# Output-projection start-up: earlier prefetch of the second pair of w_out slabs, and the residual reload consumed in two stages

A Trainium2 kernel in raw Bass, reviewed for correctness before it was run.

## The reference

~~~python
import math
import jax, jax.numpy as jnp
from jax import lax
import numpy as np
D_MODEL = 2048
BATCH = 1
SEQ = 512
DEPTH = 1
DEC_BATCH = 8
DEC_SEQ = 1
PAST_LEN = 512
PAGE_SIZE = 128
ATTN_WIDTH = D_MODEL // 2
POOL_WIDTH = D_MODEL - ATTN_WIDTH
N_HEADS = 8
HEAD_DIM = ATTN_WIDTH // N_HEADS // 2
N_QK_HEADS = 2 * N_HEADS
V_DIM = 2 * HEAD_DIM
POOL_WINDOWS = (2, 4, 8, 16)
N_POOL_GROUPS = len(POOL_WINDOWS)
POOL_GROUP = POOL_WIDTH // N_POOL_GROUPS
POOL_STATE = max(POOL_WINDOWS) - 1
PROJ_WIDTH = 3 * ATTN_WIDTH + POOL_WIDTH
D_FF = -(-(8 * D_MODEL) // (3 * 256)) * 256
PLE_DIM = 256
ROPE_THETA = 10000.0
Q_BLOCK = 128
EPS = 1e-6
kernel_name = "hybrid_diffattn_multiscale_pool_decoder_step"
def rmsnorm(x, g):
    xf = x.astype(jnp.float32)
    y = xf * lax.rsqrt(jnp.mean(xf * xf, axis=-1, keepdims=True) + EPS)
    return (y * g.astype(jnp.float32)).astype(x.dtype)
def rope(x, pos):
    half = HEAD_DIM // 2
    inv = ROPE_THETA ** (-jnp.arange(half, dtype=jnp.float32) / half)
    ang = pos.astype(jnp.float32)[:, None] * inv[None, :]
    cos = jnp.cos(ang)[:, None, :]
    sin = jnp.sin(ang)[:, None, :]
    xf = x.astype(jnp.float32)
    x1, x2 = xf[..., :half], xf[..., half:]
    return jnp.concatenate([x1 * cos - x2 * sin, x2 * cos + x1 * sin], axis=-1).astype(x.dtype)
def diff_lambda(lq1, lk1, lq2, lk2, lam_init):
    f = jnp.float32
    return (jnp.exp(jnp.sum(lq1.astype(f) * lk1.astype(f)))
            - jnp.exp(jnp.sum(lq2.astype(f) * lk2.astype(f))) + lam_init)
def prompt_diff_attention(q, k, v, lam):
    B, S = q.shape[0], q.shape[1]
    nb = S // Q_BLOCK
    scale = HEAD_DIM ** -0.5
    qb = q.reshape(B, nb, Q_BLOCK, N_HEADS, 2, HEAD_DIM).swapaxes(0, 1)
    kpos = jnp.arange(S)
    def one_block(args):
        qi, bi = args
        s = jnp.einsum('bqhcd,bkhcd->bhcqk', qi, k, preferred_element_type=jnp.float32) * scale
        qpos = bi * Q_BLOCK + jnp.arange(Q_BLOCK)
        mask = kpos[None, :] <= qpos[:, None]
        a = jax.nn.softmax(jnp.where(mask, s, -jnp.inf), axis=-1)
        w = a[:, :, 0] - lam * a[:, :, 1]
        o = jnp.einsum('bhqk,bkhe->bqhe', w.astype(v.dtype), v, preferred_element_type=jnp.float32)
        return o.astype(v.dtype)
    o = lax.map(one_block, (qb, jnp.arange(nb)))
    return o.swapaxes(0, 1).reshape(B, S, N_HEADS, V_DIM)
def sample_diff_attention(q, k_new, v_new, k_past, v_past, lam):
    DS = q.shape[1]
    P = k_past.shape[1]
    scale = HEAD_DIM ** -0.5
    s_past = jnp.einsum('bqhcd,bkhcd->bhcqk', q, k_past, preferred_element_type=jnp.float32) * scale
    s_new = jnp.einsum('bqhcd,bkhcd->bhcqk', q, k_new, preferred_element_type=jnp.float32) * scale
    causal = jnp.arange(DS)[None, :] <= jnp.arange(DS)[:, None]
    s = jnp.concatenate([s_past, jnp.where(causal, s_new, -jnp.inf)], axis=-1)
    a = jax.nn.softmax(s, axis=-1)
    w = (a[:, :, 0] - lam * a[:, :, 1]).astype(v_new.dtype)
    o = (jnp.einsum('bhqk,bkhe->bqhe', w[..., :P], v_past, preferred_element_type=jnp.float32)
         + jnp.einsum('bhqk,bkhe->bqhe', w[..., P:], v_new, preferred_element_type=jnp.float32))
    return o.astype(v_new.dtype)
def pool_mixer(u, prefix, pos0, w_pool, pool_scale):
    B, S, C = u.shape
    ext = jnp.concatenate([prefix, u], axis=1)
    cs = jnp.cumsum(ext.astype(jnp.float32), axis=1)
    cs = jnp.concatenate([jnp.zeros((B, 1, C), jnp.float32), cs], axis=1)
    L = POOL_STATE + 1
    pos = pos0 + jnp.arange(S)
    outs = []
    for g, win in enumerate(POOL_WINDOWS):
        sl = slice(g * POOL_GROUP, (g + 1) * POOL_GROUP)
        wsum = cs[:, L:L + S, sl] - cs[:, L - win:L - win + S, sl]
        cnt = jnp.minimum(pos + 1, win).astype(jnp.float32)[None, :, None]
        pooled = wsum / cnt - u[..., sl].astype(jnp.float32)
        outs.append(jnp.einsum('bsc,cd->bsd', pooled.astype(u.dtype), w_pool[g]))
    out = jnp.concatenate(outs, axis=-1) * pool_scale
    return out, ext[:, -POOL_STATE:]
def run_layer(h, p_i, pos0, pool_prefix, attend, lam_init,
              g_mix, w_in, w_out, lq1, lk1, lq2, lk2, g_sub, w_pool, pool_scale,
              g_ffn, w_gate_up, w_down, g_ple, w_ple_gate, w_ple_proj):
    B, S, _ = h.shape
    xn = rmsnorm(h, g_mix)
    proj = xn @ w_in
    q, k, v, u = jnp.split(proj, [ATTN_WIDTH, 2 * ATTN_WIDTH, 3 * ATTN_WIDTH], axis=-1)
    pos = pos0 + jnp.arange(S)
    q = rope(q.reshape(B, S, N_QK_HEADS, HEAD_DIM), pos)
    k = rope(k.reshape(B, S, N_QK_HEADS, HEAD_DIM), pos)
    v = v.reshape(B, S, N_HEADS, V_DIM)
    lam = diff_lambda(lq1, lk1, lq2, lk2, lam_init)
    o = attend(q.reshape(B, S, N_HEADS, 2, HEAD_DIM), k.reshape(B, S, N_HEADS, 2, HEAD_DIM), v, lam)
    o = (rmsnorm(o, g_sub) * (1.0 - lam_init)).reshape(B, S, ATTN_WIDTH)
    pool_out, pool_state = pool_mixer(u, pool_prefix, pos0, w_pool, pool_scale)
    h = h + jnp.concatenate([o, pool_out], axis=-1) @ w_out
    gate, up = jnp.split(rmsnorm(h, g_ffn) @ w_gate_up, 2, axis=-1)
    h = h + (jax.nn.silu(gate) * up) @ w_down
    h = h + jax.nn.sigmoid(rmsnorm(h, g_ple) @ w_ple_gate) * (p_i @ w_ple_proj)
    return h, k, v, pool_state
def setup_inputs(seed: int = 0) -> dict:
    key = jax.random.key(seed)
    ks = jax.random.split(key, 32)
    f = jnp.float32
    n_pages = PAST_LEN // PAGE_SIZE
    n_used = DEC_BATCH * n_pages
    n_pool = n_used + n_used // 4
    nrm = lambda i, shape, s: jax.random.normal(ks[i], shape, f) * s
    page_table = jax.random.permutation(ks[7], n_pool)[:n_used].reshape(DEC_BATCH, n_pages).astype(jnp.int32)
    return {
        "x_prompt": nrm(0, (BATCH, SEQ, D_MODEL), 1.0),
        "x_sample": nrm(1, (DEC_BATCH, DEC_SEQ, D_MODEL), 1.0),
        "p_prompt": nrm(2, (DEPTH, BATCH, SEQ, PLE_DIM), 1.0),
        "p_sample": nrm(3, (DEPTH, DEC_BATCH, DEC_SEQ, PLE_DIM), 1.0),
        "cache_k": nrm(4, (DEPTH, n_pool, PAGE_SIZE, N_QK_HEADS, HEAD_DIM), 1.0),
        "cache_v": nrm(5, (DEPTH, n_pool, PAGE_SIZE, N_HEADS, V_DIM), 1.0),
        "state_pool": nrm(6, (DEPTH, DEC_BATCH, POOL_STATE, POOL_WIDTH), 1.0),
        "page_table": page_table,
        "g_mix": 1.0 + nrm(8, (DEPTH, D_MODEL), 0.02),
        "w_in": nrm(9, (DEPTH, D_MODEL, PROJ_WIDTH), D_MODEL ** -0.5),
        "w_out": nrm(10, (DEPTH, D_MODEL, D_MODEL), D_MODEL ** -0.5),
        "lambda_q1": nrm(11, (DEPTH, HEAD_DIM), 0.1),
        "lambda_k1": nrm(12, (DEPTH, HEAD_DIM), 0.1),
        "lambda_q2": nrm(13, (DEPTH, HEAD_DIM), 0.1),
        "lambda_k2": nrm(14, (DEPTH, HEAD_DIM), 0.1),
        "g_sub": 1.0 + nrm(15, (DEPTH, V_DIM), 0.02),
        "w_pool": nrm(16, (DEPTH, N_POOL_GROUPS, POOL_GROUP, POOL_GROUP), POOL_GROUP ** -0.5),
        "pool_scale": 1.0 + nrm(17, (DEPTH, POOL_WIDTH), 0.02),
        "g_ffn": 1.0 + nrm(18, (DEPTH, D_MODEL), 0.02),
        "w_gate_up": nrm(19, (DEPTH, D_MODEL, 2 * D_FF), D_MODEL ** -0.5),
        "w_down": nrm(20, (DEPTH, D_FF, D_MODEL), D_FF ** -0.5),
        "g_ple": 1.0 + nrm(21, (DEPTH, D_MODEL), 0.02),
        "w_ple_gate": nrm(22, (DEPTH, D_MODEL, D_MODEL), D_MODEL ** -0.5),
        "w_ple_proj": nrm(23, (DEPTH, PLE_DIM, D_MODEL), PLE_DIM ** -0.5),
        "g_final": 1.0 + nrm(24, (D_MODEL,), 0.02),
    }
def reference(x_prompt, x_sample, p_prompt, p_sample, cache_k, cache_v, state_pool, page_table,
              g_mix, w_in, w_out, lambda_q1, lambda_k1, lambda_q2, lambda_k2, g_sub, w_pool, pool_scale,
              g_ffn, w_gate_up, w_down, g_ple, w_ple_gate, w_ple_proj, g_final):
    n_dec = x_sample.shape[0]
    past_len = page_table.shape[1] * cache_k.shape[2]
    hp, hs = x_prompt, x_sample
    kp_l, vp_l, pp_l, ks_l, vs_l, ps_l = [], [], [], [], [], []
    for li in range(DEPTH):
        lam_init = 0.8 - 0.6 * math.exp(-0.3 * li)
        params = (g_mix[li], w_in[li], w_out[li], lambda_q1[li], lambda_k1[li], lambda_q2[li],
                  lambda_k2[li], g_sub[li], w_pool[li], pool_scale[li], g_ffn[li], w_gate_up[li],
                  w_down[li], g_ple[li], w_ple_gate[li], w_ple_proj[li])
        prefix0 = jnp.zeros((hp.shape[0], POOL_STATE, POOL_WIDTH), hp.dtype)
        hp, k_p, v_p, pool_p = run_layer(hp, p_prompt[li], 0, prefix0, prompt_diff_attention,
                                         lam_init, *params)
        k_past = cache_k[li][page_table].reshape(n_dec, past_len, N_HEADS, 2, HEAD_DIM)
        v_past = cache_v[li][page_table].reshape(n_dec, past_len, N_HEADS, V_DIM)
        attend_s = lambda q, k, v, lam, kp=k_past, vp=v_past: sample_diff_attention(q, k, v, kp, vp, lam)
        hs, k_s, v_s, pool_s = run_layer(hs, p_sample[li], past_len, state_pool[li], attend_s,
                                         lam_init, *params)
        kp_l.append(k_p); vp_l.append(v_p); pp_l.append(pool_p)
        ks_l.append(k_s); vs_l.append(v_s); ps_l.append(pool_s)
    y_prompt = rmsnorm(hp, g_final)
    y_sample = rmsnorm(hs, g_final)
    return (y_prompt, y_sample, jnp.stack(kp_l), jnp.stack(vp_l), jnp.stack(pp_l),
            jnp.stack(ks_l), jnp.stack(vs_l), jnp.stack(ps_l))
_drawn_inputs = setup_inputs
def setup_inputs(seed=0):
    import zlib
    import numpy as np
    out = dict(_drawn_inputs(seed))
    spreads = {}
    factors = {'g_mix': 2.839,
     'lambda_k2': 3.322,
     'g_sub': 6.166,
     'pool_scale': 5.886,
     'g_ffn': 4.995,
     'g_ple': 8.0,
     'g_final': 2.827}
    for name, (base, spread) in spreads.items():
        noise = np.random.default_rng([zlib.crc32(name.encode()), seed]).standard_normal(out[name].shape)
        drawn = base * np.exp(spread * noise) if base else spread * noise
        out[name] = __import__('jax').numpy.asarray(drawn.astype(out[name].dtype))
    for name, factor in factors.items():
        out[name] = (out[name] * factor).astype(out[name].dtype)
    return out
~~~

## The kernel before

This version passed the check below.

Parts that the change does not touch are left out, as marked.

~~~python
from contextlib import ExitStack
import numpy as np
import concourse.bass as bass
from concourse import mybir
ALU = mybir.AluOpType
ACT = mybir.ActivationFunctionType
AX = mybir.AxisListType
F32 = mybir.dt.float32
F32R = mybir.dt.float32r
I32 = mybir.dt.int32
ds = bass.ds
P = 128
D = 2048
SEQ = 512
NB = 8
T = SEQ + NB
HT = T // 2
KD = D // P
NH = 8
HD = 64
AW = NH * P
PW = D - AW
PT = PW // P
WINDOWS = (2, 4, 8, 16)
PS = max(WINDOWS) - 1
DFF = 5632
PLE = 256
PAST = 512
PAGE = 128
NPG = PAST // PAGE
EPS = 1e-6
LAM0 = 0.8 - 0.6
SCALE = HD ** -0.5
BIG = 1e30
SL = 16 * P
CH = 4
NCH = DFF // P // CH
OUT_N = 4 * NH
FFN_N = OUT_N + KD
FFN_STEP = 3 * CH
PLE_N = FFN_N + NCH * FFN_STEP
SLABS = PLE_N + KD
MIXED = PT - 2
OUT_T = 4 * NH + MIXED
FFN_T = OUT_T + KD
FFN_TSTEP = 2 * CH + KD
PLE_T = FFN_T + NCH * FFN_TSTEP
C_ID, C_MASK, C_ONE, C_INV = 0, 128, 256, 384
C_WIN = C_INV + PT * 16
C_SEL = C_WIN + PT * 4
C_PAIR = C_SEL + len(WINDOWS) * NB
C_SGN = C_PAIR + NH
C_EPS = C_SGN + 2
C_SELX = C_EPS + 1
C_ALL = C_SELX + 2 * NH
V_MIX, V_FFN, V_PLE, V_FINAL, V_POOL, V_SUB = 0, 16, 32, 48, 64, 72
V_ALL = 73
LEAD = 6
# ... lines 59 to 68 left out
MAILS = [(name, g) for g in range(NH) for name in
         (("v", "k", "t0", "s", "w", "pv0", "t1", "pv1", "t2", "x", "t3", "o") if g < NH - 1 else
          ("v", "k", "t0", "s", "new", "w", "pv0", "t1", "pv1", "t2", "x", "t3", "coef", "norm", "o"))]
MAIL = {key: i for i, key in enumerate(MAILS)}
# ... lines 73 to 103 left out
class Steps:
# ... lines 105 to 115 left out
    def loop(self, start, end, per):
        outer = self.base + self.k
        with self.eng.Fori(start, end) as i:
            self.base, self.k = outer + (i - start) * per, 0
            yield i
# ... lines 121 to 126 left out
def layer(nc, x_prompt, x_sample, p_prompt, p_sample, cache_k, cache_v, state_pool, page_table,
# ... lines 128 to 130 left out
    q_rows = nc.dram_tensor("q_rows", (NB, AW), F32, kind="Internal").ap()
    h_spill = nc.dram_tensor("h_spill", (P, KD * T), F32, kind="Internal").ap()
# ... lines 133 to 141 left out
    with ExitStack() as ctx:
        def sb(name, shape, dt=F32, where=ctx):
            return where.enter_context(nc.sbuf_tensor(name, shape, dt))
        def ps(name, shape):
            return ctx.enter_context(nc.psum_tensor(name, shape, F32))
        def sem(name):
            return ctx.enter_context(nc.semaphore(name))
# ... lines 149 to 155 left out
        C = sb("constants", [P, C_ALL])
# ... lines 157 to 159 left out
        keys = sb("key_pages", [P, NPG, AW])
        with ExitStack() as early:
            k_now = sb("k_now", [P, T], where=early)
            q_now = sb("q_now", [P, T], where=early)
# ... lines 164 to 254 left out
        names = """
            w_low_done o_high_done o_low_done onew_low setup_landed gains_landed rope_landed x_turned state_landed misc_stored
            h_spilled x_low dotted mail_ready naturals_stored h_loaded
            pooled_low p_landed wp_landed p_copied wp_low nat_stored v_stored y_stored acc_free
            acc_ready pool_summed stats_ready setup_turned x_copied gains_ready
# ... lines 260 to 268 left out
        S = {n: sem(n) for n in names}
        raw_landed = [sem(f"raw_landed{i}") for i in range(2)]
        x_landed = [sem(f"x_landed{i}") for i in range(4)]
        k_landed = [sem(f"k_page_landed{i}") for i in range(NPG)]
        v_landed = [sem(f"v_page_landed{i}") for i in range(NPG)]
        block = ctx.enter_context(nc.Block())
        def src_in(c):
            return w_in_v[:, :, c * P:(c + 1) * P]
        @block.sync
        def _(sp):
            def load(slab, src, first=False):
                if not first:
                    sp.wait_ge(S["w_low_done"], slab.index - 1)
                k = src.shape[1]
                sp.dma_start(raw[slab.slot][:, :].rearrange("p (k n) -> p k n", k=k), src)\
                    .then_inc(raw_landed[slab.slot], 16)
            def load_pages(b, pages, source, landed, free=()):
                numbers = [sp.value_load(pt_sb[0:1, ds(b * NPG + g, 1)], min_val=0,
                                         max_val=cache_k.shape[1] - 1) for g in range(NPG)]
                if free:
                    sp.wait_ge(*free)
                for g, page in enumerate(numbers):
                    sp.dma_start(pages[:, g, :], source[ds(page, 1), :, :].rearrange("a t n -> t (a n)"))\
                        .then_inc(landed[g], 16)
            xp = x_prompt[0].rearrange("(b p) n -> p b n", p=P)
            sp.dma_start(C[:, :], const).then_inc(S["setup_landed"], 16)
            sp.dma_start(xs_nat, x_sample.rearrange("b s n -> (b s) n")).then_inc(S["setup_landed"], 16)
            sp.dma_start(x_nat[0], xp[:, :, 0:512]).then_inc(x_landed[0], 16)
            for v, at, n in ((g_mix[0], V_MIX, 16), (g_ffn[0], V_FFN, 16), (g_ple[0], V_PLE, 16),
                             (g_final, V_FINAL, 16), (pool_scale[0], V_POOL, 8), (g_sub[0], V_SUB, 1)):
                sp.dma_start(vec_nat[at:at + n, :], v.rearrange("(k p) -> k p", p=P))\
                    .then_inc(S["gains_landed"], 16)
            for i, v in enumerate((lq1, lk1, lq2, lk2)):
                sp.dma_start(lam_in[:, i, :], v).then_inc(S["gains_landed"], 16)
            sp.dma_start(pt_sb[:, :], page_table.rearrange("b n -> (b n)").rearrange("(a n) -> a n", a=1))\
                .then_inc(S["gains_landed"], 16)
            sp.dma_start(x_nat[1], xp[:, :, 512:1024]).then_inc(x_landed[1], 16)
            load(Slab(0), src_in(0), first=True)
            sp.dma_start(x_nat[2], xp[:, :, 1024:1536]).then_inc(x_landed[2], 16)
            load(Slab(1), src_in(1), first=True)
            sp.dma_start(q_now[:, :], rope[:, 0, :]).then_inc(S["rope_landed"], 16)
            sp.dma_start(nat[:, :], rope[:, 1, :]).then_inc(S["rope_landed"], 16)
            sp.wait_ge(S["x_turned"], 4)
            sp.dma_start(x_nat[0], xp[:, :, 1536:2048]).then_inc(x_landed[3], 16)
            sp.wait_ge(S["x_turned"], 8)
            sp.dma_start(region[0:NB * PS, 2048:2048 + PW], state_pool[0].rearrange("b s n -> (b s) n"))\
                .then_inc(S["state_landed"], 16)
            sp.dma_start(pool_sample[0, :, 0:PS - 1, :], state_pool[0, :, 1:PS, :])\
                .then_inc(S["misc_stored"], 16)
            sp.wait_ge(S["gains_landed"], 16 * 11)
            for h in range(2, NH):
                load(Slab(h), src_in(h))
            def load_k(h):
                load(Slab(k_slab(h)), src_in(NH + h))
            def load_v(h):
                load(Slab(v_slab(h)), src_in(2 * NH + h))
            def load_u(h):
                load(Slab(u_slab(h)), src_in(3 * NH + h))
            def load_query(b):
                sp.dma_start(qb, q_rows[b:b + 1, :].to_broadcast([P, AW])).then_inc(S["qb_landed"], 16)
            def load_mix(g):
                sp.dma_start(w_mix[g // 3].rearrange("p (k n) -> p k n", k=2), w_pool_v[g]).then_inc(S["mix_landed"], 16)
            load_pages(0, keys, k_pages, k_landed)
            load_k(0)
            load_v(0)
            load_mix(0)
            sp.wait_ge(S["h_spilled"], 16)
            sp.wait_ge(S["x_low"], KD)
            sp.wait_ge(S["squared"], KD)
            load_pages(0, pages_v, v_pages, v_landed)
            sp.wait_ge(S["q_stored"], 16)
            load_query(0)
            load_u(0)
            load_k(1)
            sp.wait_ge(S["multiplied"], NPG)
            load_query(1)
            load_pages(1, keys, k_pages, k_landed, (S["dotted"], NPG))
            load_v(1)
            def segment(g):
                load_u(g + 1)
                load_pages(g + 1, pages_v, v_pages, v_landed, (S["mail_ready"], MAIL["x", g] + 1))
                if g < NH - 2:
                    load_k(g + 2)
                    sp.wait_ge(S["multiplied"], NPG * (g + 2))
                    load_query(g + 2)
                    load_pages(g + 2, keys, k_pages, k_landed, (S["dotted"], NPG * (g + 2)))
                    load_v(g + 2)
                if g in (2, 4):
                    sp.wait_ge(S["acc_ready"], pool_turn(g - 1) + 1)
                    load_mix(g // 2)
            for g in range(NH - 1):
                segment(g)
            sp.wait_ge(S["dotted"], NPG * NB)
            load_mix(3)
            load(Slab(OUT_N), w_out_v[:, :, 0:P])
            def src_out(m):
                return w_out_v[:, :, ds(m * P, P)]
            load(Slab(OUT_N + 1), src_out(1))
            sp.wait_ge(S["o_squared"], NH)
            for a in range(2):
                sp.dma_start(late[:, a * KD * T // 2:(a + 1) * KD * T // 2],
                             h_spill[:, a * KD * T // 2:(a + 1) * KD * T // 2]).then_inc(S["h_loaded"], 16)
            sp.wait_ge(S["onew_low"], 1)
            sp.wait_ge(S["pooled_low"], PT)
            sp.dma_start(p_nat, p_prompt[0, 0].rearrange("(b p) n -> p b n", p=P)).then_inc(S["p_landed"], 16)
            sp.dma_start(ps_nat, p_sample[0].rearrange("b s n -> (b s) n")).then_inc(S["p_landed"], 16)
            with sp.Fori(1, KD // 2) as j:
                load(Slab(OUT_N, j), src_out(2 * j))
                load(Slab(OUT_N + 1, j), src_out(2 * j + 1))
            with sp.Fori(0, NCH) as c:
                with sp.Fori(0, CH) as j:
                    for s in (0, 1):
                        load(Slab(FFN_N + s, c * (FFN_STEP // 2) + j),
                             w_gu_v[:, :, ds(s * DFF + (c * CH + j) * P, P)])
                with sp.Fori(0, CH // 2) as i:
                    for s in (0, 1):
                        load(Slab(FFN_N + 2 * CH + s, c * (FFN_STEP // 2) + i),
                             w_dn_v[:, ds(c * CH, CH), ds((2 * i + s) * 4 * P, 4 * P)])
            def load_wp(j):
                sp.dma_start(wp_raw.rearrange("p (k n) -> p k n", k=2), w_pp_v[:, :, ds(j * 2 * P, 2 * P)])\
                    .then_inc(S["wp_landed"], 16)
            sp.wait_ge(S["p_copied"], 1)
            load_wp(0)
            with sp.Fori(0, KD // 2 - 1) as j:
                for s in (0, 1):
                    load(Slab(PLE_N + s, j), w_pg_v[:, :, ds((2 * j + s) * P, P)])
                sp.wait_ge(S["wp_low"], j + 1)
                load_wp(j + 1)
            for m in (KD - 2, KD - 1):
                load(Slab(PLE_N + m), w_pg_v[:, :, m * P:(m + 1) * P])
            sp.wait_ge(S["misc_stored"], 16)
            sp.wait_ge(S["naturals_stored"], 16 * 4)
            sp.wait_ge(S["nat_stored"], 16 * NH)
            sp.wait_ge(S["v_stored"], 16 * NH)
            sp.wait_ge(S["y_stored"], 16 * 5)
        @block.tensor
        def _(pe):
            def mm(o, l, r, start=True, stop=True):
                return pe.matmul(o, l, r, start=start, stop=stop)
            def product(pair, w_high, w_low, x_high, x_low, first, last):
                for n, (w, x) in enumerate(((w_high, x_high), (w_high, x_low), (w_low, x_high))):
                    for a in (0, 1):
                        ins = mm(pair[:, a, 0:HT], w, x[:, a * HT:(a + 1) * HT],
                                 start=first and n == 0, stop=last and n == 2)
                return ins
            def begin(slab, t, first=False):
                pe.wait_ge(S["w_low_done"], slab.index + 1)
                if not first:
                    pe.wait_ge(S["acc_free"], t - 1)
            def part_of(slab, pair, t, ks, waits=None):
                for k in ks:
                    if waits:
                        waits(k)
                    ins = product(pair, wh[slab.slot][:, k * P:(k + 1) * P],
                                  wl[slab.slot][:, k * P:(k + 1) * P],
                                  xh[:, k, :], xl[:, k, :], k == 0, k == KD - 1)
                    if k == KD - 1:
                        ins.then_inc(S["acc_ready"], 1)
                return ins
            def whole(slab, pair, t, waits=None, first=False):
                begin(slab, t, first)
                part_of(slab, pair, t, range(KD), waits)
            def stats(phase):
                pe.wait_ge(S["pool_summed"], KD * (phase + 1))
                for a in (0, 1):
                    ins = mm(sc[:, a, 0:HT], ones, sum_sq[:, a * HT:(a + 1) * HT])
                ins.then_inc(S["stats_ready"], 1)
            pe.wait_ge(S["setup_landed"], 32)
            for k in range(KD):
                ins = pe.transpose(mbank[:, k * NB:(k + 1) * NB], xs_nat[:, k * P:(k + 1) * P], ident[0:NB, 0:NB])
            ins.then_inc(S["setup_turned"], 1)
            pe.wait_ge(S["gains_landed"], 16 * 11)
            pe.transpose(obank[:, 0:V_ALL], vec_nat, ident[0:V_ALL, 0:V_ALL]).then_inc(S["setup_turned"], 1)
            for k in range(KD):
                if k % 4 == 0:
                    pe.wait_ge(x_landed[k // 4], 16)
                if k >= 2:
                    pe.wait_ge(S["x_copied"], k - 1)
                for b in range(4):
                    ins = pe.transpose(sc[:, k % 2, b * P:(b + 1) * P],
                                       x_nat[k // 4 % 3][:, b, k % 4 * P:(k % 4 + 1) * P], ident)
                ins.then_inc(S["x_turned"], 1)
            pe.wait_ge(S["state_landed"], 16)
            pe.wait_ge(S["gains_ready"], 1)
            for t in range(PT):
                g = t * len(WINDOWS) // PT
                ins = mm(obank[:, t * NB:(t + 1) * NB], region[0:NB * PS, 2048 + t * P:2048 + (t + 1) * P],
                         C[0:NB * PS, C_SEL + g * NB:C_SEL + (g + 1) * NB])
            ins.then_inc(S["state_summed"], 1)
            pe.wait_ge(S["state_ready"], 1)
            pe.wait_ge(S["lam_ready"], 1)
            mm(obank[:, 0:1], ones[0:1, :], lam_d).then_inc(S["neglam_summed"], 1)
            def x_waits(base):
                return lambda k: pe.wait_ge(S["x_low"], base + k + 1)
            def dense(i, n):
                slab = Slab(i)
                if n == 0:
                    begin(slab, turn(i), i < 2)
                ins = part_of(slab, acc[turn(i) % 2], turn(i), (2 * n, 2 * n + 1), x_waits(0) if i == 0 else None)
                if i == u_slab(NH - 1) and n == KD // 4 - 1:
                    ins.then_inc(S["x_read"], 1)
            for n in range(KD // 2):
# ... lines 471 to 655 left out
            def out_first(m, k):
                slab = Slab(OUT_N + m)
                w_high, w_low = (w[slab.slot][:, k * P:(k + 1) * P] for w in (wh, wl))
                pe.wait_ge(S["o_low_done"], k + 1)
# ... lines 660 to 662 left out
            def out_second(m, k):
                slab = Slab(OUT_N + m)
                w_high, w_low = (w[slab.slot][:, k * P:(k + 1) * P] for w in (wh, wl))
                mm(acc[m][:, 1, 0:HT], w_high, xh[:, k, HT:T], start=False, stop=False)
                mm(acc[m][:, 1, 0:HT], w_high, xl[:, k, HT:T], start=False, stop=False)
                mm(acc[m][:, 1, 0:HT], w_low, xh[:, k, HT:T], start=False, stop=False)
            def out_both(m, k):
                slab = Slab(OUT_N + m)
                w_high, w_low = (w[slab.slot][:, k * P:(k + 1) * P] for w in (wh, wl))
                for n, (w, x) in enumerate(((w_high, xh), (w_high, xl), (w_low, xh))):
# ... lines 673 to 680 left out
            def last_fill(i):
                if i < 8:
                    dense(u_slab(NH - 1), i)
                elif i == 8:
                    begin(Slab(OUT_N), OUT_T)
                    for k in range(4):
                        out_first(0, k)
# ... lines 688 to 692 left out
                elif i == 13:
                    begin(Slab(OUT_N + 1), OUT_T + 1)
                    for k in range(4):
                        out_first(1, k)
# ... lines 697 to 724 left out
            def out_pair(j):
                whole(Slab(OUT_N, j), acc[0], OUT_T + 2 * j)
                whole(Slab(OUT_N + 1, j), acc[1], OUT_T + 1 + 2 * j)
            whole(Slab(OUT_N, 1), acc[0], OUT_T + 2)
            natural(0, k_new, NB)
            whole(Slab(OUT_N + 1, 1), acc[1], OUT_T + 3)
            natural(1, v_new, NB)
            whole(Slab(OUT_N, 2), acc[0], OUT_T + 4)
            natural(2, u_new, 23)
            whole(Slab(OUT_N + 1, 2), acc[1], OUT_T + 5)
            pe.wait_ge(S["p_landed"], 32)
            pe.wait_ge(S["naturals_copied"], 3)
# ... lines 737 to 741 left out
            ins.then_inc(S["p_turned"], 1)
            with pe.Fori(3, KD // 2) as j:
                out_pair(j)
            def gate_up(c, j):
# ... lines 746 to 780 left out
            first_two(Slab(FFN_N), Slab(FFN_N + 1), FFN_T, 1)
            with pe.Fori(1, CH) as j:
                gate_up(0, j)
            for i in range(CH // 2):
                down(0, i)
            with pe.Fori(1, NCH) as c:
                with pe.Fori(0, CH) as j:
                    gate_up(c, j)
                for i in range(CH // 2):
# ... lines 790 to 821 left out
            turn_y(0, 0)
            with pe.Fori(1, KD // 2) as j:
                ple(j)
            turn_y(KD - 1, 1)
# ... lines 826 to 831 left out
        def _(act):
            A = Steps(act, S["act_step"])
# ... lines 834 to 985 left out
            def last_fill(i):
                if i == 0:
                    high_in(OUT_N)
                elif i == 1:
                    o_high(*range(NH - 1))
                elif i == 2:
                    pooled_high(0, 1)
                elif i == 3:
                    pooled_high(2, 3)
                    high_in(OUT_N + 1)
                elif i == 4:
                    pooled_high(4, 5)
# ... lines 998 to 1017 left out
            def out_step(j, i, more=True):
                if more:
                    after(OUT_T + i + 2 * j, Slab(OUT_N + i + 2, j))
                act.wait_ge(S["acc_free"], OUT_T + i + 2 * j + 1)
                square(1, 2 * j + i, i)
# ... lines 1023 to 1043 left out
            out_step(2, 1)
            with act.Fori(3, KD // 2 - 1) as j:
                out_step(j, 0)
                out_step(j, 1)
# ... lines 1048 to 1068 left out
            def chunk(c, last=False):
                with act.Fori(0, CH) as j:
                    gate_up(c, j)
                for i in range(CH // 2):
                    down(c, i, last)
            with act.Fori(0, NCH - 1) as c:
                chunk(c)
            chunk(NCH - 1, last=True)
# ... lines 1077 to 1085 left out
            def ple(j, more=True):
                for s in (0, 1):
# ... lines 1088 to 1103 left out
                    act.activation(h_all[:, ds(m, 1), 0:SEQ], mbank[:, :].rearrange("p (a n) -> p a n", a=1),
                                   ACT.Copy).then_inc(S["y_taken"], 1)
            with act.Fori(0, KD // 2 - 1) as j:
                ple(j)
            ple(KD // 2 - 1, more=False)
# ... lines 1109 to 1127 left out
        def _(dve):
            V = Steps(dve, S["dve_step"])
# ... lines 1130 to 1333 left out
                dve.wait_ge(S["pooled_high"], t + 1)
                stt(out=halves(xl[:, NH + t, :]), in0=pair[:, :, 0:HT], scalar=gains[:, V_POOL + t:V_POOL + t + 1],
                    in1=halves(xh[:, NH + t, :].bitcast(F32)), op0=ALU.mult,
                    op1=ALU.subtract).then_inc(S["pooled_low"], 1)
            def o_low(*ks):
                for k in ks:
                    dve.wait_ge(S["o_high_done"], k + 1)
                    tt(xl[:, k, 0:SEQ], q_all[:, k, 0:SEQ], xh[:, k, 0:SEQ].bitcast(F32), ALU.subtract).then_inc(S["o_low_done"], 1)
            def new_products():
                pn = prod_new.rearrange("p (b h c) -> p h b c", b=NB, c=2)
                V.wait()
                V.step(tt(pn[0:HD, :, :, 0], q_new[0:HD], k_new[0:HD], ALU.mult))
                tt(pn[HD:P, :, :, 1], q_new[HD:P], k_new[HD:P], ALU.mult).then_inc(S["new_products"], 1)
            def take_new_scores():
                dve.wait_ge(S["mail_ready"], MAIL["new", NH - 1] + 1)
                V.says(dve.tensor_copy(s_new, mbank[0:16, 0:NB]), S["mail_free"], MAIL["new", NH - 1] + 1)
                V.wait()
                V.step(tt(min_all, min_past, s_new, ALU.min))
                V.wait()
                tt(shift[:, 0:NB], min_all, min_past, ALU.subtract).then_inc(S["deltas"], 1)
                tt(shift[:, NB:2 * NB], min_all, s_new, ALU.subtract).then_inc(S["deltas"], 1)
            def coefs():
                dve.wait_ge(S["deltas_exped"], 1)
                V.step(tt(sum_all, sum_past, shift[:, 0:NB], ALU.mult))
                V.wait()
                V.step(tt(sum_all, sum_all, shift[:, NB:2 * NB], ALU.add))
                V.wait()
                V.step(dve.reciprocal(share, sum_all))
                V.wait()
                V.step(ts(share, share, sgnlam, None, ALU.mult))
                V.wait()
                V.step(tt(shift.rearrange("p (a b) -> p a b", a=2), shift.rearrange("p (a b) -> p a b", a=2),
                          share.rearrange("p (a b) -> p a b", a=1).to_broadcast([16, 2, NB]), ALU.mult))
                V.wait()
                tt(coef_past.rearrange("p (b r) -> p b r", b=NB),
                   ident[0:16, 0:16].rearrange("p (a r) -> p a r", a=1).to_broadcast([16, NB, 16]),
                   shift[:, 0:NB].rearrange("p (b a) -> p b a", a=1).to_broadcast([16, NB, 16]),
                   ALU.mult).then_inc(S["coefs"], 1)
                tt(coef_new.rearrange("p (b h) -> p b h", b=NB),
                   C[0:16, C_PAIR:C_PAIR + NH].rearrange("p (a h) -> p a h", a=1).to_broadcast([16, NB, NH]),
                   shift[:, NB:2 * NB].rearrange("p (b a) -> p b a", a=1).to_broadcast([16, NB, NH]),
                   ALU.mult).then_inc(S["coefs"], 1)
            def add_new():
                dve.wait_ge(S["mail_free"], MAIL["x", NH - 1] + 1)
                dve.wait_ge(S["mail_ready"], MAIL["coef", NH - 1] + 1)
                V.step(tt(prod_new, o_past, mbank[:, 0:P], ALU.mult))
                V.says(tt(new_terms.rearrange("p (b h) -> p b h", b=NB), v_new.rearrange("p h b -> p b h"),
                          mbank[:, P:P + NB * NH].rearrange("p (b h) -> p b h", b=NB), ALU.mult),
                       S["mail_free"], MAIL["coef", NH - 1] + 1)
                V.wait()
                both = prod_new.rearrange("p (n c) -> p n c", c=2)
                V.step(tt(past_terms, both[:, :, 0], both[:, :, 1], ALU.add))
                V.wait()
                V.step(tt(o_new, past_terms, new_terms, ALU.add))
                V.wait()
                tt(v_squares[:, 0:64], o_new, o_new, ALU.mult).then_inc(S["onew_squared"], 1)
            def scale_new():
                dve.wait_ge(S["mail_free"], MAIL["norm", NH - 1] + 1)
                V.step(dve.reciprocal(v_squares[:, 0:64], v_squares[:, 64:128]))
                V.wait()
                stt(out=q_all[:, :, SEQ:T], in0=o_new.rearrange("p (b h) -> p h b", b=NB), scalar=gsub,
                    in1=v_squares[:, 0:64].rearrange("p (b h) -> p h b", b=NB), op0=ALU.mult,
                    op1=ALU.mult).then_inc(S["onew_scaled"], 1)
            def last_fill(i):
                if i == 0:
                    new_products()
                elif i == 1:
                    take_new_scores()
                    low(Slab(OUT_N))
                elif i == 2:
                    o_low(*range(NH - 1))
                elif i == 3:
                    pooled_low(0, 1)
                elif i == 4:
                    pooled_low(2, 3)
                elif i == 5:
                    low(Slab(OUT_N + 1))
                    pooled_low(4, 5)
                elif i == 6:
                    coefs()
                elif i == 7:
                    add_new()
                elif i == 8:
                    mixed_low(MIXED, sc)
                    scale_new()
                    dve.wait_ge(S["onew_high"], 1)
                    tt(xl[:, 0:NH, SEQ:T], q_all[:, :, SEQ:T], xh[:, 0:NH, SEQ:T].bitcast(F32),
                       ALU.subtract).then_inc(S["onew_low"], 1)
                    o_low(NH - 1)
                    mixed_low(MIXED + 1, sc)
            segment(NH - 1, last_fill)
            def add_h(t, pair, m):
                dve.wait_ge(S["acc_ready"], t + 1)
                tile = halves(h_all[:, ds(m, 1), :].rearrange("p a t -> p (a t)"))
                tt(tile, pair[:, :, 0:HT], tile, ALU.add).then_inc(S["acc_free"], 1)
            dve.wait_ge(S["h_loaded"], 32)
            def out_step(j, s, more=True):
                add_h(OUT_T + s + 2 * j, acc[s], 2 * j + s)
                if more:
                    low(Slab(OUT_N + s + 2, j))
            def norm_low(phase, gain, slab):
                for k in range(KD):
                    if k == LEAD:
                        low(slab)
                    if k == LEAD + 3:
                        invert_root(phase)
                    norm_split(phase, gain, KD * phase, k)
                V.wait()
            for j in (0, 1, 2):
                out_step(j, 0)
                out_step(j, 1)
            dve.wait_ge(S["p_turned"], 1)
            V.step(dve.tensor_copy(p_turn[:, 0, 0:SEQ], mbank[:, :]))
            V.step(dve.tensor_copy(p_turn[:, 1, 0:SEQ], obank[:, :]))
            dve.tensor_copy(p_turn[:, :, SEQ:T], sc[:, 0, 0:2 * NB].rearrange("p (k b) -> p k b", k=2)).then_inc(S["p_copied"], 1)
            with dve.Fori(3, KD // 2 - 1) as j:
                out_step(j, 0)
                out_step(j, 1)
            out_step(KD // 2 - 1, 0)
            out_step(KD // 2 - 1, 1, more=False)
            norm_low(1, V_FFN, Slab(FFN_N + 1))
            LAST = CH - 1
            def gate_up(c, j):
                t = FFN_T + c * FFN_TSTEP + 2 * j
                number = c * CH + j
                dve.wait_ge(S["acc_ready"], t + 1)
                V.says(tt(halves(gate_row[0]), acc[0][:, :, 0:HT], halves(rstd[:, :]), ALU.mult), S["acc_free"], t + 1)
                low(Slab(FFN_N + 2, c * (FFN_STEP // 2) + j))
                dve.wait_ge(S["acc_ready"], t + 2)
                V.says(tt(halves(up_row), acc[1][:, :, 0:HT], halves(rstd[:, :]), ALU.mult), S["acc_free"], t + 2)
                V.wait()
                dve.wait_ge(S["silued"], number + 1)
                V.says(tt(act_row, up_row, silu_row[0], ALU.mult), S["act_product"], number + 1)
                V.wait()
                dve.wait_ge(S["act_high_done"], number + 1)
                tt(act_l[:, ds(j, 1), :], act_row.rearrange("p (a t) -> p a t", a=1), act_h[:, ds(j, 1), :].bitcast(F32),
                   ALU.subtract).then_inc(S["act_low_done"], 1)
                if not isinstance(j, int):
                    low(Slab(FFN_N + 3, c * (FFN_STEP // 2) + j))
            def down(c, i, last=False):
                for s in (0, 1):
                    for m in range(4):
                        add_h(FFN_T + 2 * CH + 4 * s + m + c * FFN_TSTEP + 8 * i, acc[m % 2], 8 * i + 4 * s + m)
                        if i == 0 and s == 0 and m == 1:
                            low(Slab(FFN_N + 3, c * (FFN_STEP // 2) + LAST))
                    if not (last and i == 1 and s == 1):
                        low(Slab(FFN_N + 2 * CH + s + 2, c * (FFN_STEP // 2) + i))
            def chunk(c, last=False):
                with dve.Fori(0, LAST) as j:
                    gate_up(c, j)
                gate_up(c, LAST)
                for i in range(CH // 2):
                    down(c, i, last)
            with dve.Fori(0, NCH - 1) as c:
                chunk(c)
            chunk(NCH - 1, last=True)
            def wp_low(j):
                dve.wait_ge(S["wp_high"], j + 1)
                tt(act_l[:, 2, 0:512], wp_raw, act_h[:, 2, 0:512].bitcast(F32), ALU.subtract).then_inc(S["wp_low"], 1)
            for k in (0, 1):
                dve.wait_ge(S["p_high"], k + 1)
                tt(act_l[:, k, :], p_turn[:, k, :], act_h[:, k, :].bitcast(F32), ALU.subtract).then_inc(S["p_low"], 1)
            norm_low(2, V_PLE, Slab(PLE_N + 1))
            wp_low(0)
            def ple(j, more=True):
                for s in (0, 1):
                    m = 2 * j + s
                    t = PLE_T + s + 2 * j
                    dve.wait_ge(S["acc_ready"], t + 1)
                    V.says(tt(halves(gate_row[s]), acc[s][:, :, 0:HT], halves(rstd[:, :]), ALU.mult), S["acc_free"], t + 1)
                    dve.wait_ge(S["proj_ready"], m + 1)
                    dve.wait_ge(S["silued"], NCH * CH + m + 1)
                    V.says(tt(halves(up_row), sc_t, halves(silu_row[s]), ALU.mult), S["proj_free"], m + 1)
                    V.wait()
                    tile = h_all[:, ds(m, 1), :].rearrange("p a t -> p (a t)")
                    tt(tile, tile, up_row, ALU.add).then_inc(S["h_done"], 1)
                    if more:
                        low(Slab(PLE_N + s + 2, j))
                    if s == 1 and more:
                        wp_low(j + 1)
            with dve.Fori(0, KD // 2 - 1) as j:
                ple(j)
            ple(KD // 2 - 1, more=False)
            dve.wait_ge(S["fin_root"], 2)
            dve.reciprocal(fin[:, 8:12], fin[:, 0:4]).then_inc(S["fin_inv"], 1)
            dve.reciprocal(fin[0:NB, 12:13], fin[0:NB, 4:5]).then_inc(S["fin_inv"], 1)
            dve.wait_ge(S["fin_inv"], 2)
            dve.wait_ge(S["y_taken"], KD)
            for b in (2, 3):
                blk = h_all[:, :, b * P:(b + 1) * P]
                ts(blk, blk, fin[:, 8 + b:9 + b], None, ALU.mult).then_inc(S["y_scaled"], 1)
            ts(ys_nat, ys_nat, fin[0:NB, 12:13], None, ALU.mult).then_inc(S["y_scaled"], 1)
        @block.gpsimd
        def _(pool):
            def add_squares(phase):
                pool.memset(sum_sq, 0.0).then_inc(S["pool_step"], 1)
                pool.wait_ge(S["pool_step"], phase + 1)
                def add(m, slot, first=False):
                    pool.wait_ge(S["squared"], KD * phase + m + 1)
                    if not first:
                        pool.wait_ge(S["pool_summed"], KD * phase + m)
                    pool.tensor_tensor(sum_sq, sum_sq, sq[slot], ALU.add).then_inc(S["pool_summed"], 1)
                add(0, 0, first=phase == 0)
                add(1, 1)
                with pool.Fori(1, KD // 2) as j:
                    add(2 * j, 0)
                    add(2 * j + 1, 1)
            add_squares(0)
            def multiply(g):
                pool.wait_ge(S["qb_landed"], 16 * (g + 1))
                for n in range(NPG):
# ... lines 1545 to 1552 left out
_INS = ["x_prompt", "x_sample", "p_prompt", "p_sample", "cache_k", "cache_v", "state_pool", "page_table",
        "g_mix", "w_in", "w_out", "lambda_q1", "lambda_k1", "lambda_q2", "lambda_k2", "g_sub", "w_pool",
        "pool_scale", "g_ffn", "w_gate_up", "w_down", "g_ple", "w_ple_gate", "w_ple_proj", "g_final"]
_OUTS = [(1, SEQ, D), (NB, 1, D), (1, 1, SEQ, 2 * NH, HD), (1, 1, SEQ, NH, P), (1, 1, PS, PW),
         (1, NB, 1, 2 * NH, HD), (1, NB, 1, NH, P), (1, NB, PS, PW)]
def kernel(**inputs):
    import concourse.bacc as bacc
    from concourse.bass_utils import run_bass_kernel_spmd as run
    nc = bacc.Bacc("TRN2", target_bir_lowering=False, num_devices=1, dynamic_dma_scratch_size=512)
    arrays, args = {}, []
    given = [(n, np.ascontiguousarray(inputs[n])) for n in _INS]
    for name, a in given + [("const", constants()), ("rope", rope_tables())]:
        arrays[f"in_{name}"] = a
        args.append(nc.dram_tensor(f"in_{name}", a.shape, mybir.dt.from_np(a.dtype), kind="ExternalInput").ap())
    for i, shape in enumerate(_OUTS):
        args.append(nc.dram_tensor(f"out_{i}", shape, F32, kind="ExternalOutput").ap())
# ... lines 1569 to 1572 left out
~~~

## The change

The change shortens the stall between attention and the output projection. The sync engine fetches the second pair of `w_out` slabs as soon as their raw slots are free, instead of queueing them behind the residual reload and the PLE inputs. The vector engine starts adding the projection into the residual once the first half of `h_spill` is back, since steps 0 to 2 touch only tiles 0 to 5. It waits for the second half just before the loop that reaches tiles 6 and up.

~~~diff
--- before.py
+++ after.py
@@ -363,17 +363,19 @@
             load(Slab(OUT_N), w_out_v[:, :, 0:P])
             def src_out(m):
                 return w_out_v[:, :, ds(m * P, P)]
             load(Slab(OUT_N + 1), src_out(1))
+            load(Slab(OUT_N, 1), src_out(2))
+            load(Slab(OUT_N + 1, 1), src_out(3))
             sp.wait_ge(S["o_squared"], NH)
             for a in range(2):
                 sp.dma_start(late[:, a * KD * T // 2:(a + 1) * KD * T // 2],
                              h_spill[:, a * KD * T // 2:(a + 1) * KD * T // 2]).then_inc(S["h_loaded"], 16)
             sp.wait_ge(S["onew_low"], 1)
             sp.wait_ge(S["pooled_low"], PT)
             sp.dma_start(p_nat, p_prompt[0, 0].rearrange("(b p) n -> p b n", p=P)).then_inc(S["p_landed"], 16)
             sp.dma_start(ps_nat, p_sample[0].rearrange("b s n -> (b s) n")).then_inc(S["p_landed"], 16)
-            with sp.Fori(1, KD // 2) as j:
+            with sp.Fori(2, KD // 2) as j:
                 load(Slab(OUT_N, j), src_out(2 * j))
                 load(Slab(OUT_N + 1, j), src_out(2 * j + 1))
             with sp.Fori(0, NCH) as c:
                 with sp.Fori(0, CH) as j:
@@ -1425,9 +1427,9 @@
             def add_h(t, pair, m):
                 dve.wait_ge(S["acc_ready"], t + 1)
                 tile = halves(h_all[:, ds(m, 1), :].rearrange("p a t -> p (a t)"))
                 tt(tile, pair[:, :, 0:HT], tile, ALU.add).then_inc(S["acc_free"], 1)
-            dve.wait_ge(S["h_loaded"], 32)
+            dve.wait_ge(S["h_loaded"], 16)
             def out_step(j, s, more=True):
                 add_h(OUT_T + s + 2 * j, acc[s], 2 * j + s)
                 if more:
                     low(Slab(OUT_N + s + 2, j))
@@ -1445,8 +1447,9 @@
             dve.wait_ge(S["p_turned"], 1)
             V.step(dve.tensor_copy(p_turn[:, 0, 0:SEQ], mbank[:, :]))
             V.step(dve.tensor_copy(p_turn[:, 1, 0:SEQ], obank[:, :]))
             dve.tensor_copy(p_turn[:, :, SEQ:T], sc[:, 0, 0:2 * NB].rearrange("p (k b) -> p k b", k=2)).then_inc(S["p_copied"], 1)
+            dve.wait_ge(S["h_loaded"], 32)
             with dve.Fori(3, KD // 2 - 1) as j:
                 out_step(j, 0)
                 out_step(j, 1)
             out_step(KD // 2 - 1, 0)
~~~

## The check

The check is the build for the chip, then a run in the instruction-level simulator with its race detector on. The run must end, and the outputs must be finite and agree with the reference within bounds. The ways it can end:

A. it passes
B. a data race: two accesses to the same memory (SBUF, PSUM or DRAM) that nothing orders, a PSUM bank conflict among them
C. a semaphore race: a wait that different increments can meet, or an increment or clear that is not ordered with a wait and can change what the wait sees
D. deadlock or hang: instructions wait on each other for ever, whether the build finds the cycle, the simulator stops, or the run times out
E. NaN or inf turns up in an output or on the way
F. wrong values: finite, but they differ from the reference by more than the check allows
G. a read of memory that was never written or still holds another tile's data, or an access out of bounds
H. the build refuses the kernel: no space, an operand or instruction that the hardware rules do not allow, or a check of the builder such as low-precision accumulation
I. the chip stops the program with an error

## The review, before the run

**Slab prefetch, order and counts.** `load` waits `S["w_low_done"] >= slab.index - 1`. With two slots and two slabs per trip, `Slab(OUT_N, 1)` has index OUT_N+2, so it waits for OUT_N+1 low passes. That means slab OUT_N has been split. `Slab(OUT_N + 1, 1)` waits for OUT_N+2.

The vector engine supplies these in `last_fill(1)` with `low(Slab(OUT_N))` and in `last_fill(5)` with `low(Slab(OUT_N + 1))`. The raw slot is therefore free before each overwrite.

The loop now starts at 2, so slabs 2 and 3 are loaded once, and 4 to 15 follow in pairs. The total and the order on each `raw_landed` semaphore are unchanged.

**Deadlock.** The sync engine can now block until `last_fill(5)` before it issues the reload and the `p_nat` loads. In the code shown, the fills up to 5 need `mail_ready`, `o_high_done`, `pooled_high` and the high passes. None of these needs `h_loaded` or `p_landed`. `load_mix(3)` and the first two `w_out` loads are already issued. No cycle is visible.

**Aliasing.** The reload into `late` still follows `o_squared >= NH`, so it is no earlier than before. `p_nat` still follows `onew_low` and `pooled_low`. The remaining question is whether a hidden scratch view overlaps `raw` between `last_fill(1)` and `onew_low`. Nothing shown suggests it.

**Tile ranges of the two halves.** KD·T/2 = 16·520/2 = 4160 columns, which is tiles 0 to 7. Steps j = 0, 1, 2 use m = 2j+s, at most 5, so they stay in the first half. Tiles 6 to 15 come after the new `dve.wait_ge(S["h_loaded"], 32)`. The scalar engine squares tiles only after `acc_free`, so it inherits the vector engine's order. The indices are right.

**The `h_loaded` semaphore: least trust.** Both copies are issued back to back in `for a in range(2)`, and both end with `.then_inc(S["h_loaded"], 16)`. Nothing waits between them. The old wait for 32 was the full total, so completion order did not matter. The new `dve.wait_ge(S["h_loaded"], 16)` is a partial count over two DMAs in flight.

The Trainium skill's page "DMA: Bandwidth & Descriptors" says that a DMA's 16 counts come from engines finishing independently. It warns that two DMAs sharing a semaphore can satisfy the first threshold before the first has landed.

Both transfers span 128 partitions, so each uses 16 engines. If engines 0 to 7 finish both halves, the count is 8 + 8 = 16. Engines 8 to 15 may still be writing the first half at that moment. `add_h` would then read and overwrite tile 0 while its reload is pending on other partitions. Being on the same queue does not fix this, because the same page gives no FIFO completion per issuing engine.

The rest of the code avoids this pattern. Concurrent chunks waited for separately have their own semaphores (`x_landed[i]`, `k_landed[g]`, `v_landed[g]`, `raw_landed[slot]`). Shared ones are awaited at their total in the lines shown: `setup_landed` 32, `gains_landed` 16·11, `p_landed` 32. `qb_landed` uses intermediate values, but `multiplied` orders each new load behind the previous consumption. `h_loaded` has no such order.

A race detector should object at this wait, since either transfer's increments can meet it. It could instead surface as the unordered access to `late`. It passes only if the simulator treats completions on one queue as ordered. The repair is one semaphore per half.

**Others.** Arithmetic, shapes, dtypes and PSUM use are unchanged. The added wait does not disturb the `Steps` counters.

Chances: A 12%, B 10%, C 72%, D 2%, E 0.5%, F 2%, G 1%, H 0.3%, I 0.2%.

Forecast: C.

## The result

The version failed with a semaphore race.

~~~text
SemaphoreRace: DVE (I-10568) waits for semaphore $115 h_loaded >= 16, which can be met by SP (I-1083) (incremented it to 16) and also by SP (I-1084) (incremented it to 32): on hardware the wait may pass after either.
~~~

## The repair

A later version passed the same check. Against the failing version:

~~~diff
--- before.py
+++ after.py
@@ -248,33 +248,34 @@
         acc = [ps(f"acc{i}", [P, 2, 512]) for i in range(2)]
         sc = ps("scores", [P, 2, 512])
         mbank = ps("mail_bank", [P, 512])
         obank = ps("o_bank", [P, 512])
         sc_t = sc[:, :, 0:HT]
         def out(t):
             return acc[t % 2][:, :, 0:HT]
         names = """
             w_low_done o_high_done o_low_done onew_low setup_landed gains_landed rope_landed x_turned state_landed misc_stored
-            h_spilled x_low dotted mail_ready naturals_stored h_loaded
+            h_spilled x_low dotted mail_ready naturals_stored
             pooled_low p_landed wp_landed p_copied wp_low nat_stored v_stored y_stored acc_free
             acc_ready pool_summed stats_ready setup_turned x_copied gains_ready
             state_summed state_ready lam_ready neglam_summed rotated mail_free root_ready
             x_read mix_landed mixed_ready exped scored q_stored qb_landed combined o_scaled o_ready
             new_products q_turned q_copied e_inv_ready s_minned deltas deltas_exped coefs w_past_clear
             neglam_ready naturals u_taken onew_squared onew_scaled onew_high naturals_copied
             p_turned act_low_done proj_free proj_ready hg_ready y_taken y_turned p_low fin_stats
             act_step w_high_done x_high lam_summed lam_exped swapped maxed multiplied v_ready
             o_squared pooled_high silued act_product
             act_high_done wp_high p_high h_done squared fin_root fin_inv y_scaled dve_step
             new_taken pool_step""".split()
         S = {n: sem(n) for n in names}
         raw_landed = [sem(f"raw_landed{i}") for i in range(2)]
         x_landed = [sem(f"x_landed{i}") for i in range(4)]
+        h_loaded = [sem(f"h_half_loaded{i}") for i in range(2)]
         k_landed = [sem(f"k_page_landed{i}") for i in range(NPG)]
         v_landed = [sem(f"v_page_landed{i}") for i in range(NPG)]
         block = ctx.enter_context(nc.Block())
         def src_in(c):
             return w_in_v[:, :, c * P:(c + 1) * P]
         @block.sync
         def _(sp):
             def load(slab, src, first=False):
                 if not first:
@@ -363,19 +364,19 @@
             load(Slab(OUT_N), w_out_v[:, :, 0:P])
             def src_out(m):
                 return w_out_v[:, :, ds(m * P, P)]
             load(Slab(OUT_N + 1), src_out(1))
             load(Slab(OUT_N, 1), src_out(2))
             load(Slab(OUT_N + 1, 1), src_out(3))
             sp.wait_ge(S["o_squared"], NH)
             for a in range(2):
                 sp.dma_start(late[:, a * KD * T // 2:(a + 1) * KD * T // 2],
-                             h_spill[:, a * KD * T // 2:(a + 1) * KD * T // 2]).then_inc(S["h_loaded"], 16)
+                             h_spill[:, a * KD * T // 2:(a + 1) * KD * T // 2]).then_inc(h_loaded[a], 16)
             sp.wait_ge(S["onew_low"], 1)
             sp.wait_ge(S["pooled_low"], PT)
             sp.dma_start(p_nat, p_prompt[0, 0].rearrange("(b p) n -> p b n", p=P)).then_inc(S["p_landed"], 16)
             sp.dma_start(ps_nat, p_sample[0].rearrange("b s n -> (b s) n")).then_inc(S["p_landed"], 16)
             with sp.Fori(2, KD // 2) as j:
                 load(Slab(OUT_N, j), src_out(2 * j))
                 load(Slab(OUT_N + 1, j), src_out(2 * j + 1))
             with sp.Fori(0, NCH) as c:
                 with sp.Fori(0, CH) as j:
@@ -1422,19 +1423,19 @@
                     tt(xl[:, 0:NH, SEQ:T], q_all[:, :, SEQ:T], xh[:, 0:NH, SEQ:T].bitcast(F32),
                        ALU.subtract).then_inc(S["onew_low"], 1)
                     o_low(NH - 1)
                     mixed_low(MIXED + 1, sc)
             segment(NH - 1, last_fill)
             def add_h(t, pair, m):
                 dve.wait_ge(S["acc_ready"], t + 1)
                 tile = halves(h_all[:, ds(m, 1), :].rearrange("p a t -> p (a t)"))
                 tt(tile, pair[:, :, 0:HT], tile, ALU.add).then_inc(S["acc_free"], 1)
-            dve.wait_ge(S["h_loaded"], 16)
+            dve.wait_ge(h_loaded[0], 16)
             def out_step(j, s, more=True):
                 add_h(OUT_T + s + 2 * j, acc[s], 2 * j + s)
                 if more:
                     low(Slab(OUT_N + s + 2, j))
             def norm_low(phase, gain, slab):
                 for k in range(KD):
                     if k == LEAD:
                         low(slab)
                     if k == LEAD + 3:
@@ -1442,19 +1443,19 @@
                     norm_split(phase, gain, KD * phase, k)
                 V.wait()
             for j in (0, 1, 2):
                 out_step(j, 0)
                 out_step(j, 1)
             dve.wait_ge(S["p_turned"], 1)
             V.step(dve.tensor_copy(p_turn[:, 0, 0:SEQ], mbank[:, :]))
             V.step(dve.tensor_copy(p_turn[:, 1, 0:SEQ], obank[:, :]))
             dve.tensor_copy(p_turn[:, :, SEQ:T], sc[:, 0, 0:2 * NB].rearrange("p (k b) -> p k b", k=2)).then_inc(S["p_copied"], 1)
-            dve.wait_ge(S["h_loaded"], 32)
+            dve.wait_ge(h_loaded[1], 16)
             with dve.Fori(3, KD // 2 - 1) as j:
                 out_step(j, 0)
                 out_step(j, 1)
             out_step(KD // 2 - 1, 0)
             out_step(KD // 2 - 1, 1, more=False)
             norm_low(1, V_FFN, Slab(FFN_N + 1))
             LAST = CH - 1
             def gate_up(c, j):
                 t = FFN_T + c * FFN_TSTEP + 2 * j
~~~

## Which parts matter

Each of these was run through the same check:

- only the part of the repair at lines 272 to 272 (from `k_landed = [sem(f"k_page_landed{i}") for i in range(NPG)]`) of the failing version: failed with a semaphore race, as before
- the repair without its part at lines 257 to 257 (from `h_spilled x_low dotted mail_ready naturals_stored h_loaded`) of the failing version: passed the check

## Why

The fault lies in two places read together. In the sync engine's `for a in range(2)`, both reload copies end with `.then_inc(S["h_loaded"], 16)`, and no wait stands between them. The loop is a Python loop, so it emits two DMAs, and both can be in flight at once. In the vector engine the change replaced the wait for 32 with `dve.wait_ge(S["h_loaded"], 16)`.

The old threshold of 32 was the sum of both increments. Neither copy alone, nor any mixture short of both, can reach it, so completion order did not matter. A threshold of 16 means "the first half is back" only if the first copy's increments arrive first. Nothing in the code makes that so.

The tool message states this directly. The DVE wait `h_loaded >= 16` "can be met by SP (I-1083) (incremented it to 16) and also by SP (I-1084) (incremented it to 32)". The consecutive numbers fit the two trips of that loop. In the simulated order I-1083 came first, but the message adds that "on hardware the wait may pass after either". The second wait, for 32, is the full total, and the message does not name it.

The split of the data itself was sound. Half of `h_spill` is 16·520/2 = 4160 columns, which is tiles 0 to 7. Steps 0 to 2 touch tiles 0 to 5, or columns below 3120. The fault is only in how the arrival of the first half is known.

The repair gives each half its own semaphore in three connected edits:
- `h_loaded = [sem(f"h_half_loaded{i}") for i in range(2)]` creates the pair.
- `.then_inc(h_loaded[a], 16)` ties each copy to its own semaphore.
- `dve.wait_ge(h_loaded[0], 16)` and `dve.wait_ge(h_loaded[1], 16)` each wait for the full count of exactly one DMA.

After this, only one DMA can raise the semaphore that each of these two waits reads. This cures the fault and does more than quiet the checker, because 16 on `h_loaded[0]` now means that the first half has landed.

The runs of parts agree. Adding only the list failed as before, since the DMAs and waits still used `S["h_loaded"]`. Leaving the old name in `names` and applying the rest passed, so removing it is tidying. The increments and the two waits were not run separately.

The other half of the change has nothing to do with the fault. The early `load(Slab(OUT_N, 1), src_out(2))` and its partner, and the loop starting at 2, are all present in the repaired version, which passed.

Going back to one wait for 32 before step 0 while keeping the prefetch should also remove the race, at the cost of the early start. That was not run.

The evidence does not settle whether the simulated values were wrong, since the result shows the race and no comparison of values. It also does not show whether `add_h` would ever run early enough to meet unfinished data, because it waits for `acc_ready` as well. The definitions of `late` and `h_all` are among the lines left out. That they share memory is inferred from the old wait standing before `add_h`.

## On a chip

Harm is possible on a chip: the Trainium skill's page "DMA: Bandwidth & Descriptors" says that a DMA's engines count up independently, and that two DMAs in flight on one semaphore can pass a threshold before the first has fully landed, with stale partitions observed in one test program. Here, if `late` and `h_all` share memory as inferred, `add_h` could then read bytes that the reload has not yet replaced, or have its sum overwritten when the reload lands. No chip run of this kernel is shown, and whether the timing would expose it is open.

## The review in hindsight

The review forecast C, and the tool message confirms both the letter and the wait it named.

The deciding step was to read the lowered wait against its producers: "The new `dve.wait_ge(S["h_loaded"], 16)` is a partial count over two DMAs in flight." It first noted that the old 32 was the total, which explains why the version before was safe. It then worked an example, 8 + 8 = 16, showing that even a mixture of both copies meets the threshold.

Comparing with the kernel's other semaphores also helped. `x_landed[i]`, `k_landed[g]` and `raw_landed[slot]` show one semaphore per transfer or per buffer, and `qb_landed` shows how intermediate values stay safe when consumption orders the next load. The proposed fix, one semaphore per half, is the one that passed.

It also cleared the prefetch by counting `slab.index - 1` against the `low` calls, and the passing version still contains those loads. No real flaw appears.

## What to carry to other kernels

When a wait on a shared semaphore is lowered from the full total to a part of it, list every increment that may be in flight at that moment. If more than one DMA can supply the count, the wait does not say which one landed, or that any one has landed in full, even when both were issued in order from one engine. Check whether the wait can be for the total of all those increments, or whether each DMA that is waited for separately has its own semaphore; where a semaphore is reused, check that each new DMA is ordered behind the wait for the one before. Declaring the new semaphore is not enough: the increments and the waits must move to it.
